# A change to a kernel

A Trainium2 kernel in Tile. Each change is traced through the code before it is run; then its result is given, and at the end why.

## The inputs

From the reference program:

~~~python
D_MODEL = 2048
BATCH = 1
SEQ = 512
DEPTH = 1
DEC_BATCH = 8
DEC_SEQ = 16
PAST_LEN = 512
CHUNK = 64
Q_BLOCK = 128
A_HEADS = 8
A_DK = 64
A_DV = 2 * A_DK
A_WIDTH = A_HEADS * A_DV
B_HEAD = 64
B_WIDTH = D_MODEL - A_WIDTH
B_HEADS = B_WIDTH // B_HEAD
W_RANK = 64
A_RANK = 64
G_RANK = 128
RW_COLS = 3 * B_WIDTH + W_RANK + A_RANK + G_RANK
RW_SPLITS = [B_WIDTH, 2 * B_WIDTH, 3 * B_WIDTH, 3 * B_WIDTH + W_RANK, 3 * B_WIDTH + W_RANK + A_RANK]
IN_COLS = 3 * A_WIDTH + RW_COLS
D_FF = 5632
FFN_CONV = 3
EPS = 1e-6
GN_EPS = 64e-5
kernel_name = 'hymba_diffattn_rwkv7_convffn_stream'
_first_inputs = setup_inputs
_narrow_inputs = setup_inputs
~~~

## The kernel

This version passes the check below. Parts that the changes do not touch are left out, as marked.

~~~python
import math
from contextlib import ExitStack
import concourse.bass as bass
import concourse.tile as tile
from concourse import mybir
from concourse._compat import with_exitstack
F32 = mybir.dt.float32
F16 = mybir.dt.float16
I32 = mybir.dt.int32
AF = mybir.ActivationFunctionType
ALU = mybir.AluOpType
AX = mybir.AxisListType
P = 128
D = 2048
KD = 16
TP = 512
NS = 8
TS = 16
T = TP + NS * TS
HN = ((0, 384), (384, 640))
HF = ((320, 640), (0, 320))
DFF = 5632
NPAIR = DFF // P
SECS = (6, 6, 6, 2, 6, 6, 6, 6)
HT = T // 2
NPE = 4
WS = 3
WF = 4
WH = 5
RING = 4
NE = 2
EPS = 1e-6
GN_EPS = 64e-5
SW = 64.0
SH = 16.0
INV = 1.0 / (SW * SH)
LAM_INIT = 0.8 - 0.6 * math.exp(-0.3 * 0)
C_DEC = math.exp(-0.5)
V_BADA = 0
V_GPM = 96
V_GPO = 112
V_GPF = 128
V_GPOF = 144
V_MU = 160
V_W0 = 186
V_A0 = 194
V_KK = 202
V_KA = 210
V_RK = 218
V_LNW = 226
V_LNB = 234
V_GSUB = 242
NV = V_GSUB + 1
C_BONE = 0
C_CEN = 128
C_MP = 256
C_MS = 320
C_SM = 384
C_DP = 386
C_DS = 450
C_SEL = 530
C_NEG = 539
C_LM = 795
C_E16 = 797
NC = 813
C_ID = NC
# ... lines 67 to 76 left out
    same = s[:, None] // 16 == t[None, :] // 16
# ... lines 78 to 96 left out
class Interleave:
    SLACK = 0.4
    class Task:
        def __init__(self, gen, prio, t):
            self.gen, self.prio, self.t, self.want, self.held, self.send = gen, prio, t, None, [], None
    def __init__(self):
        self.on = False
        self.clk = 0.0
        self.eng = {"A": 0.0, "V": 0.0}
        self.cur = None
        self.tasks = []
        self.mk = None
        self.busy_pump = False
    def start(self, banks):
        self.on = True
        self.free_at = {b: 0.0 for b in banks}
        self.pinned = set()
    def off(self):
        self.on = False
    def pe(self, cost):
        self.clk += cost
        if self.cur:
            self.cur.t = self.clk + 0.2
    def op(self, e, cost):
        s = max(self.eng[e], self.cur.t if self.cur else self.clk)
        self.eng[e] = s + cost
        if self.cur:
            self.cur.t = self.eng[e] + 0.12
    def wait(self, us):
        if self.cur:
            self.cur.t = max(self.cur.t, self.clk) + us
    def spawn(self, gen, prio, t=None):
        if t is None:
            t = self.cur.t if self.cur else self.clk
        self.tasks.append(self.Task(gen, prio, t))
        self.tasks.sort(key=lambda z: z.prio)
    def take(self):
        b = min((b for b in self.free_at if b not in self.pinned), key=lambda b: self.free_at[b])
        self.pinned.add(b)
        return b
    def unpin(self, b):
        self.pinned.discard(b)
        self.free_at[b] = self.cur.t if self.cur else self.clk
    def ready(self, z, now):
        w = z.want
        if callable(w):
            return w()
        if z.t + self.SLACK > now:
            return False
        n = w[1] if isinstance(w, tuple) else (w or 0)
        return n <= sum(1 for b, t in self.free_at.items() if b not in self.pinned and t + self.SLACK <= now)
    def resume(self, z):
        w, send = z.want, None
        if callable(w):
            z.t = max(z.t, self.clk)
        elif isinstance(w, tuple):
            send = [self.take() for _ in range(w[1])]
        elif w:
            bs = sorted((b for b in self.free_at if b not in self.pinned), key=lambda b: self.free_at[b])[:w]
            z.held = bs
            send = [self.mk(b) for b in bs]
            for b in bs:
                self.free_at[b] = 1e18
        prev, self.cur = self.cur, z
        z.t = max(z.t, self.clk)
        try:
            z.want = z.gen.send(send) if w is not None or send is not None else next(z.gen)
        except StopIteration:
            self.tasks.remove(z)
        for b in z.held:
            self.free_at[b] = z.t
        z.held = []
        self.cur = prev
    def pump(self):
        if not self.on or self.cur:
            return
        go = True
        while go:
            go = False
            for z in list(self.tasks):
                if self.ready(z, self.clk):
                    self.resume(z)
                    go = True
                    break
    def step(self):
        assert self.tasks
        self.pump()
        self.clk += 0.1
    def drain(self, cond):
        while not cond():
            self.step()
@with_exitstack
def layer_kernel(ctx: ExitStack, tc: tile.TileContext, xT, cT, vecs, consts, lamv, wada1, wada2,
# ... lines 190 to 193 left out
    def nm(s):
        uid[0] += 1
        return f"{s}_{uid[0]}"
    S = Interleave()
    MUL, ADD, SUB = ALU.mult, ALU.add, ALU.subtract
    def free(o):
        n = 1
        for d in o.shape[1:]:
            n *= d
        return n
    def mm(out, lhsT, rhs, start, stop):
        nc.tensor.matmul(out, lhsT, rhs, start=start, stop=stop, skip_group_check=True)
        n = free(out)
        if rhs.dtype == F16:
            S.pe(n / 2400 + 0.002)
        else:
            m = out.shape[0]
            S.pe(max(64, n) * 4 / 2400 / (4 if m <= 32 else 2 if m <= 64 else 1) + 0.005)
    def act(out, in_, func, scale=1.0, bias=0.0, accum=None):
        if accum is None:
            nc.scalar.activation(out, in_, func, scale=scale, bias=bias)
        else:
            nc.scalar.activation(out, in_, func, scale=scale, bias=bias, accum_out=accum)
        S.op("A", free(out) * 0.838e-3 + 0.09)
        if S.cur:
            S.cur.t += 0.13
    def tt(out, a, b, op):
        nc.vector.tensor_tensor(out, a, b, op)
        S.op("V", free(out) * 1.04e-3 + 0.07)
    def ts(out, a, s1, s2=None, op0=ALU.mult, op1=None):
        if op1 is None:
            nc.vector.tensor_scalar(out, a, s1, None, op0)
        else:
            nc.vector.tensor_scalar(out, a, s1, s2, op0, op1)
        S.op("V", free(out) * 0.55e-3 + 0.07)
    def stt(out, a, s, b, op0, op1):
        nc.vector.scalar_tensor_tensor(out, a, s, b, op0, op1)
        S.op("V", free(out) * 1.04e-3 + 0.07)
    def cpy(out, a, psum=False):
        nc.vector.tensor_copy(out, a)
        S.op("V", free(out) * (1.04e-3 if psum else 0.55e-3) + 0.07)
    def rec(out, a):
        nc.vector.reciprocal(out, a)
        S.op("V", free(out) * 6.5e-3 + 0.07)
    def rmax(out, a):
        nc.vector.reduce_max(out, a, axis=AX.X)
        S.op("V", free(a) * 1.04e-3 + 0.07)
    cp = ctx.enter_context(tc.tile_pool(name="cp", bufs=1))
    dr = ctx.enter_context(tc.tile_pool(name="dr", bufs=1, space=bass.MemoryType.DRAM))
    pp = ctx.enter_context(tc.tile_pool(name="pp", bufs=1, space=bass.MemoryType.PSUM))
    wp = ctx.enter_context(tc.tile_pool(name="wp", bufs=1))
    ap_ = ctx.enter_context(tc.tile_pool(name="ap", bufs=1))
    def bank(i):
        return pp.tile([P, 512], F32, tag=f"b{i}", name=nm("ps"))
    S.mk = bank
    class Rot:
        def __init__(self, ids):
            self.ids, self.i = ids, 0
        def __call__(self):
            b = bank(self.ids[self.i % len(self.ids)])
            self.i += 1
            return b
    ident = cp.tile([P, P], F32, name="ident")
    ones = cp.tile([P, P], F32, name="ones")
    ggm = cp.tile([P, KD, 9], F32, name="ggm")
    gsf = cp.tile([P, KD, 9], F32, name="gsf")
    shf = cp.tile([P, KD, 9], F32, name="shf")
    ggf = cp.tile([P, KD, 9], F32, name="ggf")
    mxd = [dr.tile([P, 2, T], F16, name=f"mxd{i}") for i in range(KD)]
    x1d = dr.tile([P, KD, T], F32, name="x1d")
    def split(hl, st, n):
        act(hl[:, 0, :n], st[:, :n], AF.Copy, scale=SW)
        stt(hl[:, 1, :n], st[:, :n], SW, hl[:, 0, :n], MUL, SUB)
    wpools = [(wp, WS)]
    def unit(src, n):
        st = wp.tile([P, 1024], F32, tag="ws", bufs=WS, name=nm("ws"))
        nc.sync.dma_start(st[:, :n], src)
        hl = wp.tile([P, 2, 1024], F16, tag="wh", bufs=WH, name=nm("wh"))
        split(hl, st, n)
        return hl
    def gstep(ps, it, rhs, n0, n1, first, last):
        hl, kk, k = it
        n = n1 - n0
        wh_, wl_ = hl[:, 0, kk * P:(kk + 1) * P], hl[:, 1, kk * P:(kk + 1) * P]
        rh, rl = rhs(k, 0, n0, n1), rhs(k, 1, n0, n1)
        mm(ps[:, :n], wh_, rh, first, False)
        mm(ps[:, :n], wh_, rl, False, False)
        mm(ps[:, :n], wl_, rh, False, last)
    def gemm(ps, order, rhs, n0, n1):
        for i, it in enumerate(order):
            gstep(ps, it, rhs, n0, n1, i == 0, i == len(order) - 1)
            S.pump()
    def rsqrt(out, src, pool, tag):
        shp = list(src.shape)
        y = pool.tile(shp, F32, tag=tag + "y", name=nm("rsy"))
        t = pool.tile(shp, F32, tag=tag + "t", name=nm("rst"))
        hx = pool.tile(shp, F32, tag=tag + "h", name=nm("rsh"))
        ts(t.bitcast(I32), src.bitcast(I32), 1, None, ALU.arith_shift_right)
        ts(y.bitcast(I32), t.bitcast(I32), -1, 0x5F3759DF, MUL, ADD)
        ts(hx, src, -0.5)
        for it in range(3):
            tt(t, y, y, MUL)
            tt(t, t, hx, MUL)
            stt(out if it == 2 else y, t, 1.5, y, ADD, MUL)
    def split_act(hl, src, n0, n1):
        act(hl[:, 0, n0:n1], src, AF.Copy)
        tt(hl[:, 1, n0:n1], src, hl[:, 0, n0:n1], SUB)
    def sv(ap2):
        return ap2.rearrange("p (s t) -> p s t", t=TS)
    def sb(v):
        return v.unsqueeze(2).broadcast_to([P, NS, TS])
    hT = ap_.tile([P, KD, 2, T], F16, tag="A", name="hT")
    def rh_h(k, part, n0, n1):
        return hT[:, k, part, n0:n1]
    START = (49, 48, 24, 32, 40)
    mix_pool = ctx.enter_context(ExitStack())
    mc = mix_pool.enter_context(tc.tile_pool(name="mc", bufs=1))
    cst = mc.tile([P, NC], F32, name="cst")
    vec = mc.tile([P, NV], F32, name="vec")
    cta = mc.tile([P, KD, 32], F32, name="cta")
    ssh = mc.tile([P, 26, NS], F32, name="ssh")
    sho = mc.tile([P, 26, 9], F32, name="sho")
    w0h = mc.tile([P, 8], F32, name="w0h")
    a0h = mc.tile([P, 8], F32, name="a0h")
    nkk_v = mc.tile([P, 8], F32, name="nkk_v")
    ka2 = mc.tile([P, 8], F32, name="ka2")
    kb2 = mc.tile([P, 8], F32, name="kb2")
    gsub = mc.tile([P, 1], F32, name="gsub")
    lam = mc.tile([P, 1], F32, name="lam")
    dpl = mc.tile([P, 64], F32, name="dpl")
    dsl = mc.tile([P, 80], F32, name="dsl")
    lpa = mix_pool.enter_context(tc.tile_pool(name="lpa", bufs=1))
    def ext_tile():
        return lpa.tile([P, 1 + TP + NS * (TS + 1)], F32, tag="ext", bufs=3, name=nm("ext"))
    def ext_s(e):
        return e[:, 1 + TP:].rearrange("p (s t) -> p s t", t=TS + 1)
    def ext_mix(pool, e, idx, tag):
        es = ext_s(e)
        x = pool.tile([P, T], F32, tag=tag, name=nm(tag))
# ... lines 333 to 344 left out
    with ExitStack() as sx:
        sp = sx.enter_context(tc.tile_pool(name="sp", bufs=1))
        cin = sp.tile([P, KD, 9], F32, name="cin")
        gsm = sp.tile([P, KD, 9], F32, name="gsm")
        shm = sp.tile([P, KD, 9], F32, name="shm")
        lam_in = sp.tile([P, 4, 64], F32, name="lam_in")
        xs = [sp.tile([P, T], F32, name=f"x_{j}") for j in range(KD)]
# ... lines 352 to 361 left out
        cth = sp.tile([P, KD, 9], F32, name="cth")
# ... lines 363 to 365 left out
        acc = sp.tile([P, T], F32, name="sqs")
        for j in range(KD):
            sq = acc if j == 0 else sp.tile([P, T], F32, tag="sq", bufs=3, name=nm("sq"))
# ... lines 369 to 374 left out
        ms = sp.tile([P, 5], F32, name="ms")
        rs = sp.tile([P, 5], F32, name="rs")
        ts(ms, stb[:, 0:5], 1.0 / D, EPS, MUL, ADD)
        rsqrt(rs, ms, sp, "rq")
        rb = sp.tile([P, T], F32, name="rb")
        for n0, n1 in HN:
# ... lines 381 to 384 left out
        b1 = sp.tile([P, KD], F32, name="b1")
        g16 = sp.tile([P, KD], F32, name="g16")
# ... lines 387 to 395 left out
        for j in range(KD):
# ... lines 397 to 400 left out
            for a in range(4):
                w = sp.tile([P, 1024], F32, tag="wa", bufs=8, name=nm("wa"))
# ... lines 403 to 406 left out
            asb = sp.tile([P, 256], F32, tag="asb", bufs=2, name=nm("asb"))
# ... lines 408 to 413 left out
            xn = sp.tile([P, T], F32, tag="xn", bufs=2, name=nm("xn"))
            tt(xn, xs[j], rb, MUL)
            hf = sp.tile([P, T], F32, tag="hf", bufs=2, name=nm("hf"))
# ... lines 417 to 436 left out
        lpr = sp.tile([P, 2, 64], F32, name="lpr")
        lsm = sp.tile([P, 2], F32, name="lsm")
        tt(lpr, lam_in[:, 0:4:2, :], lam_in[:, 1:4:2, :], MUL)
        nc.vector.reduce_sum(lsm, lpr, axis=AX.X)
        act(lsm, lsm, AF.Exp)
        stt(lam, lsm[:, 0:1], LAM_INIT, lsm[:, 1:2], ADD, SUB)
        lco = sp.tile([P, 2], F32, name="lco")
        lam1 = sp.tile([P, 1], F32, name="lam1")
# ... lines 445 to 461 left out
    lp = mix_pool.enter_context(tc.tile_pool(name="lp", bufs=1, reuse_waits="tile"))
# ... lines 463 to 466 left out
    fl = set()
    tq = lpa.tile([P, 256], F32, name="tq")
    tpb = bank(4)
    nc.tensor.matmul(tpb[:, 0:128], ident, ident, start=True, stop=True)
    nc.tensor.matmul(tpb[:, 128:256], ident, ident, start=True, stop=True)
    nc.vector.transpose(out=tq[0:32, 0:256], in_=tpb[32:64, 0:256])
    nc.vector.transpose(out=tq[32:64, 0:256], in_=tpb[96:128, 0:256])
    nc.vector.transpose(out=tq[64:96, 0:128], in_=ident[0:32, 0:128])
    nc.vector.transpose(out=tq[64:96, 128:256], in_=ident[64:96, 0:128])
    nc.scalar.activation(tq[96:128, 0:128], tpb[0:32, 0:128], AF.Copy)
    nc.scalar.activation(tq[96:128, 128:256], tpb[64:96, 0:128], AF.Copy)
    nc.gpsimd.dma_start(yT[:, 0, 0:256], tq)
    def in_chunk(ci, evac):
        us = [unit(winT[ci, :, u * 1024:(u + 1) * 1024], 1024) for u in range(2)]
        order = [(us[k // 8], k % 8, k) for k in range(KD)]
        for h, (n0, n1) in enumerate(HN):
            ps = gb()
            gemm(ps, order, rh_h, n0, n1)
            evac(h, n0, n1, ps)
    def rw_in(ci):
        e = ext_tile()
        def ev(h, n0, n1, ps):
            if h == 0:
                act(e[:, 1:385], ps[:, 0:384], AF.Copy, scale=INV)
            else:
                act(e[:, 385:513], ps[:, 0:128], AF.Copy, scale=INV)
                act(ext_s(e)[:, :, 1:TS + 1], sv(ps[:, 128:256]), AF.Copy, scale=INV)
        in_chunk(ci, ev)
        return e
    HS = (slice(0, 64), slice(64, 128))
    HB = (slice(0, 32), slice(64, 96))
    HK = (slice(32, 64), slice(96, 128))
    HB16 = (slice(0, 16), slice(64, 80))
    NB = 10
    wrow = lp.tile([P, 20], F32, name="wrow")
    nc.vector.memset(wrow, 1.0)
    zer = lp.tile([P, T], F32, tag="pts", name="zer")
    nc.vector.memset(zer, 0.0)
    tds = [dr.tile([2 * NB, 32, 2, 32], F32, name=f"td{i}") for i in range(2)]
# ... lines 506 to 508 left out
    v32 = lambda z: z.rearrange("p (b t) -> p b t", t=32)
    segs = {}
    def on_halves(pst, fn):
        for (n0, n1), ps in zip(HN, pst):
            fn(ps[:, :n1 - n0], n0, n1)
    class Seg:
        def __init__(self):
            self.AR = lp.tile([P, NB, 64], F32, tag="AR", bufs=2, name=nm("AR"))
            self.GB = lp.tile([P, NB, 128], F32, tag="GB", bufs=2, name=nm("GB"))
            self.VT = lp.tile([P, NB, 64], F32, tag="VT", bufs=2, name=nm("VT"))
    def rwkv(c, er, ek, ev):
# ... lines 520 to 529 left out
        wl = lp.tile([P, 256], F32, tag="lora", bufs=2, name=nm("lora"))
        nc.sync.dma_start(wl, lora[c])
        L0 = lp.tile([P, T], F32, tag="L0", name=nm("L0"))
        L1 = lp.tile([P, T], F32, tag="L1", name=nm("L1"))
        th = lp.tile([P, T], F32, tag="th", name=nm("th"))
        nk = lp.tile([P, T], F32, tag="nk", name=nm("nk"))
        t2 = lp.tile([P, T], F32, tag="t2", name=nm("t2"))
        dcol = lp.tile([P, 24], F32, tag="dcol", bufs=2, name=nm("dcol"))
        bo = lp.tile([P, T], F32, tag="bo", bufs=2, name=nm("bo"))
        S.wait(3.0)
        pst = yield 2
        on_halves(pst, lambda ps, n0, n1: mm(ps, wl[0:64, 0:P], tw[0:64, n0:n1], True, True))
        on_halves(pst, lambda ps, n0, n1: act(L1[:, n0:n1], ps, AF.Tanh, scale=0.5, bias=w0h[:, c:c + 1]))
        pst = yield 2
# ... lines 544 to 547 left out
        cur, nxt = L1, L0
# ... lines 549 to 561 left out
        sq = lp.tile([P, T], F32, tag="t2", name=nm("sq"))
# ... lines 563 to 577 left out
        def bonus():
            pst = yield 2
            on_halves(pst, lambda ps, n0, n1: mm(ps, cst[:, C_BONE:C_BONE + P], t2[:, n0:n1], True, True))
            on_halves(pst, lambda ps, n0, n1: tt(bo[:, n0:n1], xv[:, n0:n1], ps, MUL))
            fl.add(("bonus", c))
        S.spawn(bonus(), 1)
        S.spawn(chain(c, wl, dcol, bo), 0)
        for s in range(2):
# ... lines 586 to 588 left out
            AR, GB, VT = sg_.AR, sg_.GB, sg_.VT
            BT = lp.tile([P, NB, 64], F32, tag="BT", name=nm("BT"))
# ... lines 591 to 604 left out
            pst = yield 2
# ... lines 606 to 612 left out
            gd = dr.tile([2 * NB, 32, 32], F32, tag="gd", bufs=2, name=nm("gd"))
# ... lines 614 to 645 left out
    def inverse(c, s, gd):
        GB, VT = segs[c, s].GB, segs[c, s].VT
        td = tds[s]
        S.wait(4.0)
        yield 0
        AU = lp.tile([4 * NB, 16, 16], F32, tag="AU", bufs=2, name=nm("AU"))
        TU = lp.tile([4 * NB, 2, 16, 16], F32, tag="TU", bufs=2, name=nm("TU"))
# ... lines 653 to 655 left out
        X = TU[:, 0]
        tuf = TU.rearrange("p u t j -> p (u t j)")
        nc.gpsimd.memset(tuf, 0.0)
        nc.gpsimd.memset(tuf[:, 0:256:17], 1.0)
        S.wait(4.0)
        yield 0
        for k in range(15):
            n, m = 15 - k, k + 1
            tm = lp.tile([4 * NB, 64], F32, tag="fs", bufs=2, name=nm("fs"))
# ... lines 665 to 668 left out
        cpy(TU[:, 1], X.rearrange("p t j -> p j t"))
# ... lines 670 to 673 left out
        S.wait(4.0)
        yield 0
        for h in range(2):
            nc.sync.dma_start(VT[HB[h]], td[NB * h:NB * h + NB].rearrange("b t u j -> t b (u j)"))
        S.wait(4.0)
        yield 0
        ps, = yield 1
        UT = lp.tile([P, NB, 16], F32, tag="UT", name=nm("UT"))
# ... lines 682 to 687 left out
        ps, = yield 1
# ... lines 689 to 694 left out
        pst = yield 2
# ... lines 696 to 703 left out
    def first(sg_, i, pc, rhs_s, w):
        N = 64 * w
        def vrep(h):
            v = sg_.VT[HK[h], i, :]
            return v if w == 1 else v.unsqueeze(1).broadcast_to([32, w, 64])
        for h in range(2):
            mm(pc[HB[h], 0:N], sg_.AR[HS[h], i, 0:32], rhs_s(h), True, False)
        for h in range(2):
            mm(pc[HK[h], 0:N], ident[HK[h], HK[h]], vrep(h), True, True)
        for h in range(2):
            mm(pc[HB[h], 0:N], sg_.GB[HK[h], i, 0:32], vrep(h), False, True)
    def streams(c, ys, dcol):
        sn = lp.tile([P, NS, 64], F32, tag="sn", name=nm("sn"))
        nc.sync.dma_start(sn, wkv0[c])
        yield lambda: ("seg", c, 1) in fl
        sg_ = segs[c, 1]
        GB, AR = sg_.GB, sg_.AR
        for q in range(4):
            b = 6 + q
            pc, = yield 1
            first(sg_, b, pc, lambda h: sn[HS[h], 2 * q:2 * q + 2, :], 2)
            XV = lp.tile([P, 128], F32, tag="XVs", name=nm("XVs"))
            tt(XV.rearrange("p (w v) -> p w v", v=64), pc[:, 0:128].rearrange("p (w v) -> p w v", v=64),
               cst[:, C_SM:C_SM + 2].unsqueeze(2).broadcast_to([P, 2, 64]), MUL)
            pc, = yield 1
            for h in range(2):
                mm(pc[HS[h], 0:128], GB[HS[h], b, 64:128], XV[HS[h], :], True, True)
            for h in range(2):
                mm(pc[HS[h], 128:160], XV[HS[h], 0:64], GB[HS[h], b, 32:64], True, False)
            for h in range(2):
                mm(pc[HS[h], 128:160], XV[HS[h], 64:128], GB[HS[h], b, 32:64], False, False)
            for i in range(2):
                for h in range(2):
                    mm(pc[HS[h], 128 + 16 * i:144 + 16 * i], sn[HS[h], 2 * q + i, :],
                       AR[HS[h], b, 32 + 16 * i:48 + 16 * i], False, i == 1)
            for i in range(2):
                stt(sn[:, 2 * q + i, :], sn[:, 2 * q + i, :], dcol[:, 16 + 2 * q + i:17 + 2 * q + i],
                    pc[:, 64 * i:64 * i + 64], MUL, ADD)
            act(ys[:, TP + 32 * q:TP + 32 * q + 32], pc[:, 128:160], AF.Copy)
        nc.gpsimd.dma_start(wkvs[c], sn)
        fl.add(("streams", c))
    def chain(c, wl, dcol, bo):
        if c:
            yield lambda: ("chain", c - 1) in fl and ("streams", c - 1) in fl
        if c > 1:
            yield lambda: ("out", c - 2) in fl
        ys = lp.tile([P, T], F32, tag="ys", bufs=2, name=nm("ys"))
        S.spawn(streams(c, ys, dcol), 1)
        St = lp.tile([P, 64], F32, tag="S", bufs=3, name=nm("S"))
        nc.gpsimd.memset(St, 0.0)
        yield lambda: ("seg", c, 0) in fl
        yi, = yield ("pin", 1)
        yb = bank(yi)
        for b in range(16):
# ... lines 758 to 761 left out
            sg_ = segs[c, s]
            GB, AR = sg_.GB, sg_.AR
            pc, = yield 1
            first(sg_, i, pc, lambda h: St[HS[h], :], 1)
            XV = lp.tile([P, 64], F32, tag="XV", bufs=2, name=nm("XV"))
            cpy(XV, pc[:, 0:64], psum=True)
            pc, = yield 1
            for h in range(2):
                mm(pc[HS[h], 0:64], GB[HS[h], i, 64:128], XV[HS[h], :], True, True)
            S2 = lp.tile([P, 64], F32, tag="S", bufs=3, name=nm("S"))
            stt(S2, St, dcol[:, b:b + 1], pc[:, 0:64], MUL, ADD)
            t_chain = S.cur.t
            for h in range(2):
                mm(yb[HS[h], 32 * b:32 * b + 32], XV[HS[h], :], GB[HS[h], i, 32:64], b == 0, False)
            for h in range(2):
                mm(yb[HS[h], 32 * b:32 * b + 32], St[HS[h], :], AR[HS[h], i, 32:64], False, True)
            S.cur.t = t_chain
            St = S2
        S.cur.t = max(S.cur.t, S.clk + 0.2)
        act(ys[:, 0:TP], yb, AF.Copy)
        S.unpin(yi)
# ... lines 783 to 788 left out
        pst = yield 2
        on_halves(pst, lambda ps, n0, n1: mm(ps, cst[:, C_CEN:C_CEN + P], ys[:, n0:n1], True, True))
        sq = lp.tile([P, T], F32, tag="t3", name=nm("sqy"))
        on_halves(pst, lambda ps, n0, n1: act(sq[:, n0:n1], ps, AF.Square))
        on_halves(pst, lambda ps, n0, n1: act(ys[:, n0:n1], ps, AF.Copy))
        vp, = yield 1
        for i in range(5):
            mm(vp[:, 2 * i:2 * i + 2], sq[:, i * P:(i + 1) * P], cst[:, C_BONE:C_BONE + P:64], True, True)
        vs = lp.tile([P, 10], F32, tag="vs", name=nm("vs"))
        vr = lp.tile([P, 10], F32, tag="vr", name=nm("vr"))
        ts(vs, vp[:, 0:10], 1.0 / 64, GN_EPS, MUL, ADD)
        rsqrt(vr, vs, lp, "vq")
        for n0, n1 in HN:
            ps, = yield 1
            for i in range(n0 // P, n1 // P):
                for h in range(2):
                    mm(ps[HS[h], i * P - n0:(i + 1) * P - n0],
                       vr[:, 2 * i + h:2 * i + h + 1].broadcast_to([P, 64]), ident, True, True)
            tt(ys[:, n0:n1], ys[:, n0:n1], ps[:, :n1 - n0], MUL)
        act(ys, ys, AF.Identity, scale=vec[:, V_LNW + c:V_LNW + c + 1], bias=vec[:, V_LNB + c:V_LNB + c + 1])
        tt(ys, ys, bo, ADD)
        pst = yield 2
# ... lines 811 to 813 left out
        hl = lp.tile([P, T], F32, tag="t3", name=nm("hl")).bitcast(F16).rearrange("p (u t) -> p u t", u=2)
# ... lines 815 to 817 left out
    qbd = [lp.tile([P, NS, 32], F32, name=f"qbd{i}") for i in range(2)]
    for z in qbd:
        nc.vector.memset(z, 0.0)
    def softmax(s_ps, n, pt, D_out, dmask, extra):
        mx = lp.tile([P, 2], F32, tag="mx", bufs=3, name=nm("mx"))
        sm = lp.tile([P, 2], F32, tag="sm", bufs=3, name=nm("sm"))
# ... lines 824 to 833 left out
        ts(D_out, dmask, sm[:, 0:1])
        S.wait(0.7)
    def sub_norm(osb, n, tag):
        ssq = lp.tile([P, n], F32, tag="ssq" + tag, name=nm("ssq"))
        rr = lp.tile([P, n], F32, tag="rr" + tag, name=nm("rr"))
        for i in range(n):
            jk = lp.tile([P, P], F32, tag="jk" + tag, name=nm("jk"))
# ... lines 841 to 844 left out
        for i in range(n):
            dg = lp.tile([P, P], F32, tag="dga" + tag, bufs=2, name=nm("dga"))
            ts(dg, ident, rr[:, i:i + 1])
            dgs.append(dg)
        S.wait(0.7)
        return dgs
    ring_src = [src for h in range(8) for g in range(2)
                for src in [ckT[h, 4 * g + i] for i in range(4)] + [cvN[h, g, k] for k in range(4)]]
    ring = []
    def ring_fill(n):
        if n < len(ring_src):
            z = lp.tile([P, 512], F32, tag="ckv", bufs=RING, name=nm("ckv"))
            src = ring_src[n]
            nc.sync.dma_start(z if len(src.shape) == 2 else z.rearrange("p (i d) -> p i d", d=P), src)
            ring.append((z, max(S.clk, S.cur.t if S.cur else 0.0) + 4.0))
    for n in range(RING):
        ring_fill(n)
    def attn_streams(h, qb, kT, vtk):
        osb = lp.tile([P, 2, P], F32, tag="osbs", name=nm("osbs"))
        for g in range(2):
# ... lines 865 to 876 left out
            nw = lp.tile([P, P], F32, tag="nw", name=nm("nw"))
            tt(nw, sp2[:, 0:P], cst[:, C_NEG + g * P:C_NEG + (g + 1) * P], ADD)
            pt = lp.tile([P, T], F32, tag="pts", name=nm("pts"))
            Dm = lp.tile([P, 80], F32, tag="Dms", name=nm("Dms"))
# ... lines 881 to 885 left out
            aT = lp.tile([P, 5, 80], F32, tag="aTs", name=nm("aTs"))
# ... lines 887 to 902 left out
        tp, = yield 1
        for i in range(2):
            mm(tp[:, i * P:(i + 1) * P], osb[:, i, :], dgs[i], True, True)
        om = lp.tile([P, NS * TS], F32, tag="oms", name=nm("oms"))
        act(sv(om), tp[:, 0:256].rearrange("p (s t) -> p s t", t=32)[:, :, 0:16], AF.Copy, scale=gsub[:, 0:1])
        hl = lp.tile([P, 2, NS * TS], F16, tag="hls", name=nm("hls"))
# ... lines 909 to 911 left out
    def attn_prompt(h, g, osb, qT, kT, vtk):
        for q in range(g, 8, 2):
# ... lines 914 to 917 left out
            pt = lp.tile([P, 512], F32, tag=f"ptp{g}", name=nm("ptp"))
            Dm = lp.tile([P, 64], F32, tag=f"Dmp{g}", name=nm("Dmp"))
# ... lines 920 to 925 left out
            aT = lp.tile([P, 4, 64], F32, tag=f"aTp{g}", name=nm("aTp"))
# ... lines 927 to 938 left out
    def attn_prompt_end(h, osb):
        yield lambda: ("apq", h, 0) in fl and ("apq", h, 1) in fl
        om = ext_tile() if h == ALT else lp.tile([P, T], F32, tag="vT", name=nm("om"))
# ... lines 942 to 947 left out
        hl = lp.tile([P, TP], F32, tag="ptp0", name=nm("hlp")).bitcast(F16).rearrange("p (u t) -> p u t", u=2)
# ... lines 949 to 952 left out
    ALT = 6
    def attention(h, qb, qT, kT, vT):
        if h:
            yield lambda: attended(h - 1)
        vtk = lp.tile([P, 5, P], F32, tag="vtk", name=nm("vtk"))
# ... lines 958 to 962 left out
        osb = lp.tile([P, 4, P], F32, tag="osbp", name=nm("osbp"))
# ... lines 964 to 968 left out
    def attn_in(h):
# ... lines 970 to 972 left out
        else:
            qT = lp.tile([P, TP], F32, tag="qT", name=nm("qT"))
            kT = lp.tile([P, T], F32, tag="kT", name=nm("kT"))
            vT = lp.tile([P, T], F32, tag="vT", name=nm("vT"))
        def ev_q(hf, n0, n1, ps):
            if hf == 0:
                act(qT[:, 0:384], ps[:, 0:384], AF.Copy, scale=INV)
            else:
                act(qT[:, 384:512], ps[:, 0:128], AF.Copy, scale=INV)
                for m in range(2):
                    act(qb[HS[m], :, 16 * m:16 * m + 16], sv(ps[HS[m], 128:256]), AF.Copy, scale=INV)
        def ev_to(dst):
            def f(hf, n0, n1, ps):
                act(dst[:, n0:n1], ps[:, :n1 - n0], AF.Copy, scale=INV)
            return f
# ... lines 988 to 994 left out
    def ada():
        for i, out, g_off, kind in comps:
            acc = lp.tile([P, 512], F32, tag="acc", name=nm("acc"))
            for k in range(KD):
                ws = []
                for u in range(2):
                    w = wp.tile([P, 1024], F32, tag="ws", bufs=WS, name=nm("wa"))
                    nc.sync.dma_start(w, wada2[i, k, u])
                    ws.append(w)
                S.wait(6.0)
                ab, = yield 1
                for u in range(2):
# ... lines 1007 to 1011 left out
                else:
                    tt(acc, acc, ab, ADD)
                S.wait(3.0)
                yield 0
            tp, = yield 1
# ... lines 1017 to 1045 left out
    mt = ap_.tile([P, KD, 2, T], F16, tag="A", name="mt")
    there = [k for k in range(KD) if ("out", k - 8) in fl or ("as", k) in fl and ("ap", k) in fl]
    KORD = there + [k for k in range(KD) if k not in there]
    NT = len(there)
    def rh_m(k, part, n0, n1):
        return mt[:, k, part, n0:n1]
    def out_units(j):
        us = [unit(woutT[j, :, u * 1024:(u + 1) * 1024], 1024) for u in range(2)]
        return [(us[k // 8], k % 8, k) for k in KORD]
    def load_mt(ks):
        for k in ks:
            nc.sync.dma_start(mt[:, k], mxd[k])
# ... lines 1058 to 1064 left out
        n0, n1 = HF[hf]
# ... lines 1066 to 1077 left out
    hp = ctx.enter_context(tc.tile_pool(name="hp", bufs=1, reuse_waits="tile"))
    FB = hp.tile([P, 7, 8, 2, HT], F16, tag="B", name="FB")
    op_pool = ctx.enter_context(ExitStack())
    op = op_pool.enter_context(tc.tile_pool(name="op", bufs=1, reuse_waits="tile"))
    mo = op.tile([P, KD, T], F32, name="mo")
    class SumSq:
        def __init__(self, pool, tags=("qa", "sq", "rbt"), ps=None):
            self.pool, self.acc, self.tags, self.ps, self.n = pool, None, tags, ps, 0
        def add(self, src):
            first = self.acc is None and self.ps is None
            sq = self.pool.tile([P, HT], F32, tag=self.tags[not first], bufs=2, name=nm("sq"))
            act(sq, src, AF.Square)
            if self.ps is not None:
                return sq
            if first:
                self.acc = sq
            else:
                nc.gpsimd.tensor_tensor(self.acc, self.acc, sq, ADD)
        def sum(self, sq, first, last):
            for i in range(5):
                mm(self.ps[0:64, i:i + 1], sq[:, 64 * i:64 * i + 64], ones[:, 0:1], first and i == 0, last)
        def rstd(self, ps=None):
            if self.ps is None:
                self.ps = ps
                self.sum(self.acc, True, True)
            rs = self.pool.tile([64, 5], F32, tag="rs", bufs=2, name=nm("rs"))
            ms = self.pool.tile([64, 5], F32, tag="ms", bufs=2, name=nm("ms"))
            ts(ms, self.ps[0:64, 0:5], 1.0 / D, EPS, MUL, ADD)
            rsqrt(rs, ms, self.pool, "nq")
            return rs
        def rows(self, ps, rs):
            for i in range(5):
                mm(ps[:, 64 * i:64 * i + 64], rs[:, i:i + 1].broadcast_to([64, P]), ident[0:64, 0:64], True, True)
            rb = self.pool.tile([P, HT], F32, tag=self.tags[2], bufs=2, name=nm("rbt"))
            act(rb, ps[:, :HT], AF.Copy)
            return rb
    def gate_add(out, src, res, gg, n0, n1):
        p1 = min(n1, TP) - n0
        stt(out[:, 0:p1], src[:, 0:p1], gg[:, 0:1], res[:, 0:p1], MUL, ADD)
        if n1 > TP:
            tt(sv(src[:, p1:n1 - n0]), sv(src[:, p1:n1 - n0]), sb(gg[:, 1:9]), MUL)
            tt(out[:, p1:n1 - n0], src[:, p1:n1 - n0], res[:, p1:n1 - n0], ADD)
    def form(i, k, src):
        split_act(FB[:, i, k], src, 0, HT)
    def post_mix(hf, sums):
        n0, n1 = HF[hf]
        xts = []
        def xload(j):
            xts.append(op.tile([P, HT], F32, tag="xt", bufs=8, name=nm("xt")))
            nc.sync.dma_start(xts[-1], xT[:, j, n0:n1])
        for j in range(6):
            xload(j)
        S.wait(2.0)
        yield 0
        ps, = yield 1
        rs = sums.rstd(ps)
        ps, = yield 1
# ... lines 1135 to 1141 left out
        for j in range(KD):
# ... lines 1143 to 1155 left out
            if j % 2:
                yield 0
        S.wait(2.0)
        yield 0
        if hf:
# ... lines 1161 to 1165 left out
        ps, = yield 1
        rb = sums.rows(ps, rs)
        t0 = S.cur.t
# ... lines 1169 to 1212 left out
        S.cur.t = max(S.eng["A"], S.eng["V"])
        yield 0
        fl.add(("h2", 0))
    def parts(k):
        (a0, a1), (b0, b1) = HF
        return mo[:, k, a0:a1], mo[:, k, b0:b1], mo[:, 8 + k, b0:b1], shf[:, k, 0:1], shf[:, 8 + k, 0:1]
    dsh = op.tile([P, 8], F32, name="dsh")
    tt(dsh, shf[:, 8:16, 0], shf[:, 0:8, 0], SUB)
    sums = [SumSq(op) for _ in HF]
    def out_done(j, hf, ps):
        n0, n1 = HF[hf]
        act(mo[:, j, n0:n1], ps[:, :HT], AF.Copy, scale=INV)
        sums[hf].add(mo[:, j, n0:n1])
    for hf, (n0, n1) in enumerate(HF):
# ... lines 1227 to 1235 left out
    for hf, (n0, n1) in enumerate(HF):
# ... lines 1237 to 1245 left out
    def product(ps, hl, i, first, last):
        for k in range(8):
            gstep(ps, (hl, k, k), lambda k, part, n0, n1: FB[:, i, k, part, :], 0, HT, first and k == 0, last and k == 7)
            S.pump()
    def wload(ci, u):
        st = wtile()
        nc.sync.dma_start(st, wupT[ci, :, u * 1024:(u + 1) * 1024])
        return st
    def wsplit(st):
        hl = wp.tile([P, 2, 1024], F16, tag="wh", bufs=WH, name=nm("wh"))
        split(hl, st, 1024)
        return hl
    def wtile():
        uid[1] += 1
        pool, bufs = wpools[uid[1] % len(wpools)]
        return pool.tile([P, 1024], F32, tag="ws", bufs=bufs, name=nm("ws"))
    ea = ap_.tile([P, NPE, 4, HT], F32, tag="A", name="ea")
# ... lines 1263 to 1265 left out
    def next_unit():
        if loads:
            hls.append(wsplit(wload(*loads.pop(0))))
        return hls.pop(0)
# ... lines 1270 to 1274 left out
        ps = pg[gv]
# ... lines 1276 to 1281 left out
        ps = pg[gv]
# ... lines 1283 to 1290 left out
    fp = ctx.enter_context(tc.tile_pool(name="fp", bufs=1, reuse_waits="tile"))
    wpools += [(fp, WF), (fp, WF), (wp, WS), (fp, WF), (wp, WS), (fp, WF)]
    cwv = fp.tile([P, 264], F32, name="cwv")
    nc.sync.dma_start(cwv, cwT)
    EW = 2 + TP + NS * (TS + 2)
    ZW = EW - 2
    fb = Rot([2, 3, 4, 5, 6, 7, 0, 1])
    PS = TP - HT
    def half(t):
        return fp.tile([P, HT], F32, tag=t, bufs=2, name=nm(t))
    def up_pair(m, e1, e2):
        def to_first(fn, e):
            fn(e[:, 2 + HT:2 + TP], slice(0, PS), lambda z: z)
            fn(e[:, 2 + TP:].rearrange("p (s t) -> p s t", t=TS + 2)[:, :, 2:TS + 2], slice(PS, HT), sv)
# ... lines 1305 to 1340 left out
    for si, npair in enumerate(SECS):
        acts = []
        hist = fp.tile([P, 2, 6, 2 * NS], F32, tag="hist", bufs=1, name=nm("hist"))
        last2 = fp.tile([P, 2, 6, 2 * (NS + 1)], F32, tag="last2", bufs=1, name=nm("last2"))
        for gv in range(2):
            nc.sync.dma_start(hist[:, gv, 0:npair, :], chist[:, 44 * gv + m0:44 * gv + m0 + npair, :])
        for m in range(npair):
            es2 = []
            for gv in range(2):
                e = fp.tile([P, EW], F32, tag="fe", bufs=3, name=nm("fe"))
# ... lines 1351 to 1356 left out
            for gv, e in enumerate(es2):
# ... lines 1358 to 1362 left out
                zt = fp.tile([P, EW], F32, tag="z", bufs=3, name=nm("z"))
# ... lines 1364 to 1372 left out
            ah = fp.tile([P, 2, T], F16, tag="act", bufs=7, name=nm("act"))
# ... lines 1374 to 1381 left out
        def down_units(j):
            st = wtile()
            n = npair * P
            nc.sync.dma_start(st[:, :n], wdnT[j, :, m0 * P:m0 * P + n])
            hl = wp.tile([P, 2, 1024], F16, tag="wh", bufs=WH, name=nm("wh"))
            split(hl, st, n)
            return [(hl, k, k) for k in range(npair)]
        f = f or ap_.tile([P, KD, T], F32, tag="A", name="f")
# ... lines 1390 to 1399 left out
        else:
            x1 = hp.tile([P, KD, T], F32, tag="B", name="x1")
# ... lines 1402 to 1447 left out
    lora = asc(np.stack([wa_, f("w_g2").reshape(P, 8, P)], 2).transpose(1, 0, 2, 3).reshape(8, P, 256))
# ... lines 1449 to 1455 left out
_OUTS = [("yT", (P, KD, T)), ("kTo", (8, P, T)), ("vTo", (8, P, T)), ("wkvp", (8, P, 64)),
# ... lines 1457 to 1462 left out
    vr = o["vTo"].transpose(2, 0, 1)
# ... lines 1464 to 1467 left out
    return tuple(asc(z) for z in (
        y[:TP].reshape(1, TP, D), y[TP:].reshape(NS, TS, D),
        kr[:TP].reshape(1, 1, TP, 8, P), vr[:TP].reshape(1, 1, TP, 8, P),
        wp_, sh[0:1].reshape(1, 1, -1), cv[0:1].reshape(1, 1, 2, -1),
        kr[TP:].reshape(1, NS, TS, 8, P), vr[TP:].reshape(1, NS, TS, 8, P),
        ws_, sh[1:].reshape(1, NS, -1), cv[1:].reshape(1, NS, 2, -1)))
def kernel(**inputs):
# ... lines 1475 to 1482 left out
    for name, a in lay.items():
        arrays[f"in_{name}"] = a
        args.append(nc.dram_tensor(f"in_{name}", a.shape, _mybir.dt.from_np(a.dtype), kind="ExternalInput").ap())
    for name, shape in _OUTS:
        args.append(nc.dram_tensor(f"out_{name}", shape, _mybir.dt.float32, kind="ExternalOutput").ap())
# ... lines 1488 to 1492 left out
~~~

## The check

Each version is built for the chip and then run in the instruction-level simulator with its race detector on. The run must end, and the outputs must be finite and agree with the reference within bounds. A version can fail by a data race, a semaphore race, a deadlock, NaN or inf, wrong values, a read of memory that it has not written, or a refusal by the build. The simulator fills memory that was never written with NaN and refuses most reads of bytes that still belong to an earlier tile. Tile gives a tile its slot at its first write; tiles of one tag take their slots in the order in which the code first writes them, while other ready work may be reordered; a deadlock over slots is found when the kernel is built. The race detector takes semaphore waits and drains, with what follows from them, as order. Queue order serves between TensorE's matmuls and transposes, except in the row-tile case below; on another engine it does not order a compute instruction's write after an earlier compute instruction's read, whatever the distance. It also counts as data races, when nothing orders them, two engines on one PSUM bank and 32-partition quadrant, reads included; two matmuls from different row tiles of one tiling mode into one bank and quadrant; and two Pool instructions in which different Q7 cores both read or both write the same 16 partitions, the cores being counted from each operand's start partition. A wait on an engine's compute instruction covers its earlier compute instructions. Most reads of SBUF or PSUM bytes last written under another tensor's name are refused, padding included.

## Change 1, to the kernel above

~~~diff
--- before.py
+++ after.py
@@ -27,6 +27,9 @@
 WS = 3
 WF = 4
 WH = 5
+YI = 4
+YG = 1
+YS = 0
 RING = 4
 NE = 2
 EPS = 1e-6
@@ -95,7 +98,7 @@
     c[:, C_E16:C_E16 + 16] = (p % 32)[:, None] == np.arange(16)[None, :]
     return c
 class Interleave:
-    SLACK = 0.4
+    SLACK = (0.1, 0.1, 0.1, 0.1)
     class Task:
         def __init__(self, gen, prio, t):
             self.gen, self.prio, self.t, self.want, self.held, self.send = gen, prio, t, None, [], None
@@ -141,10 +144,11 @@
         w = z.want
         if callable(w):
             return w()
-        if z.t + self.SLACK > now:
+        slack = self.SLACK[z.prio]
+        if z.t + slack > now:
             return False
         n = w[1] if isinstance(w, tuple) else (w or 0)
-        return n <= sum(1 for b, t in self.free_at.items() if b not in self.pinned and t + self.SLACK <= now)
+        return n <= sum(1 for b, t in self.free_at.items() if b not in self.pinned and t + slack <= now)
     def resume(self, z):
         w, send = z.want, None
         if callable(w):
@@ -238,6 +242,12 @@
     def rmax(out, a):
         nc.vector.reduce_max(out, a, axis=AX.X)
         S.op("V", free(a) * 1.04e-3 + 0.07)
+    def rsum(out, a):
+        nc.vector.reduce_sum(out, a, axis=AX.X)
+        S.op("V", free(a) * 1.04e-3 + 0.07)
+    def tp(out, a):
+        nc.vector.transpose(out=out, in_=a)
+        S.op("V", free(out) * 1.04e-3 + 0.07)
     cp = ctx.enter_context(tc.tile_pool(name="cp", bufs=1))
     dr = ctx.enter_context(tc.tile_pool(name="dr", bufs=1, space=bass.MemoryType.DRAM))
     pp = ctx.enter_context(tc.tile_pool(name="pp", bufs=1, space=bass.MemoryType.PSUM))
@@ -465,17 +475,6 @@
     S.start([2, 3, 4, 5, 6, 7])
     gb = Rot([0, 1])
     fl = set()
-    tq = lpa.tile([P, 256], F32, name="tq")
-    tpb = bank(4)
-    nc.tensor.matmul(tpb[:, 0:128], ident, ident, start=True, stop=True)
-    nc.tensor.matmul(tpb[:, 128:256], ident, ident, start=True, stop=True)
-    nc.vector.transpose(out=tq[0:32, 0:256], in_=tpb[32:64, 0:256])
-    nc.vector.transpose(out=tq[32:64, 0:256], in_=tpb[96:128, 0:256])
-    nc.vector.transpose(out=tq[64:96, 0:128], in_=ident[0:32, 0:128])
-    nc.vector.transpose(out=tq[64:96, 128:256], in_=ident[64:96, 0:128])
-    nc.scalar.activation(tq[96:128, 0:128], tpb[0:32, 0:128], AF.Copy)
-    nc.scalar.activation(tq[96:128, 128:256], tpb[64:96, 0:128], AF.Copy)
-    nc.gpsimd.dma_start(yT[:, 0, 0:256], tq)
     def in_chunk(ci, evac):
         us = [unit(winT[ci, :, u * 1024:(u + 1) * 1024], 1024) for u in range(2)]
         order = [(us[k // 8], k % 8, k) for k in range(KD)]
@@ -507,7 +506,7 @@
         nc.gpsimd.dma_start(z.rearrange("b (q t) u j -> (b q) (t u j)", q=4), zer[0:8 * NB, 0:512])
     v16 = lambda z: z.rearrange("p (b t) -> p b t", t=16)
     v32 = lambda z: z.rearrange("p (b t) -> p b t", t=32)
-    segs = {}
+    segs, ytks = {}, {}
     def on_halves(pst, fn):
         for (n0, n1), ps in zip(HN, pst):
             fn(ps[:, :n1 - n0], n0, n1)
@@ -602,6 +601,8 @@
             tt(BT[:, :, 0:32], v32(th[:, tk]), v32(Rc[:, tk]), MUL)
             tt(BT[:, :, 32:64], v32(xk[:, tk]), v32(Rc[:, tk]), MUL)
             tt(AR[:, :, 32:64], v32(xr[:, tk]), v32(Dc[:, tk]), MUL)
+            if YS:
+                yield 0
             pst = yield 2
             for i in range(NB):
                 for h in range(2):
@@ -648,8 +649,10 @@
         td = tds[s]
         S.wait(4.0)
         yield 0
-        AU = lp.tile([4 * NB, 16, 16], F32, tag="AU", bufs=2, name=nm("AU"))
-        TU = lp.tile([4 * NB, 2, 16, 16], F32, tag="TU", bufs=2, name=nm("TU"))
+        if c or s:
+            yield lambda: ("inv", 2 * c + s - 1) in fl
+        AU = lp.tile([4 * NB, 16, 16], F32, tag="AU", name=nm("AU"))
+        TU = lp.tile([4 * NB, 2, 16, 16], F32, tag="TU", name=nm("TU"))
         for d in range(2):
             o = slice(16 * d, 16 * d + 16)
             nc.sync.dma_start(AU[2 * NB * d:2 * NB * d + 2 * NB], gd[:, o, o])
@@ -666,11 +669,14 @@
             tt(tv, X[:, k:k + 1, 0:m].broadcast_to([4 * NB, n, m]),
                AU[:, k, k + 1:16].unsqueeze(2).broadcast_to([4 * NB, n, m]), MUL)
             tt(X[:, k + 1:16, 0:m], X[:, k + 1:16, 0:m], tv, ADD)
+            if k % YI == YI - 1:
+                yield 0
         cpy(TU[:, 1], X.rearrange("p t j -> p j t"))
         for d in range(2):
             o = slice(16 * d, 16 * d + 16)
             for u in range(2):
                 nc.sync.dma_start(td[:, o, u, o], TU[2 * NB * d:2 * NB * d + 2 * NB, u])
+        fl.add(("inv", 2 * c + s))
         S.wait(4.0)
         yield 0
         for h in range(2):
@@ -701,110 +707,129 @@
             for h in range(2):
                 act(GB[HB[h], 5 * u:5 * u + 5, 32:128], pst[u][HB[h], 0:480].rearrange("p (b k) -> p b k", k=96), AF.Copy)
         fl.add(("seg", c, s))
-    def first(sg_, i, pc, rhs_s, w):
-        N = 64 * w
-        def vrep(h):
-            v = sg_.VT[HK[h], i, :]
-            return v if w == 1 else v.unsqueeze(1).broadcast_to([32, w, 64])
+    QH = tuple(slice(32 * q, 32 * q + 32) for q in range(4))
+    def first(sg_, i, pc, rhs_s, rhs_v, start):
         for h in range(2):
-            mm(pc[HB[h], 0:N], sg_.AR[HS[h], i, 0:32], rhs_s(h), True, False)
+            mm(pc[HS[h]], sg_.AR[HS[h], i, :], rhs_s(h), start, False)
         for h in range(2):
-            mm(pc[HK[h], 0:N], ident[HK[h], HK[h]], vrep(h), True, True)
-        for h in range(2):
-            mm(pc[HB[h], 0:N], sg_.GB[HK[h], i, 0:32], vrep(h), False, True)
-    def streams(c, ys, dcol):
+            mm(pc[HB[h]], sg_.GB[HK[h], i, 0:32], rhs_v(h), False, True)
+    def streams(c, dcol):
         sn = lp.tile([P, NS, 64], F32, tag="sn", name=nm("sn"))
         nc.sync.dma_start(sn, wkv0[c])
-        yield lambda: ("seg", c, 1) in fl
-        sg_ = segs[c, 1]
-        GB, AR = sg_.GB, sg_.AR
+        yield lambda: ("seg", c, 1) in fl and ("yt", c) in fl
+        ytk, sg_ = ytks[c], segs[c, 1]
+        GB, VT = sg_.GB, sg_.VT
+        XV = lp.tile([P, 4, 2, 64], F32, tag="XVs", name=nm("XVs"))
+        msk = cst[:, C_SM:C_SM + 2]
+        m4 = msk.unsqueeze(1).unsqueeze(3).broadcast_to([P, 4, 2, 64])
+        vrep = VT[:, 6:10, :].unsqueeze(2).broadcast_to([P, 4, 2, 64])
+        pi = yield ("pin", 2)
+        pc, p2 = [bank(i).rearrange("p (q w v) -> p q w v", q=4, w=2) for i in pi]
         for q in range(4):
-            b = 6 + q
-            pc, = yield 1
-            first(sg_, b, pc, lambda h: sn[HS[h], 2 * q:2 * q + 2, :], 2)
-            XV = lp.tile([P, 128], F32, tag="XVs", name=nm("XVs"))
-            tt(XV.rearrange("p (w v) -> p w v", v=64), pc[:, 0:128].rearrange("p (w v) -> p w v", v=64),
-               cst[:, C_SM:C_SM + 2].unsqueeze(2).broadcast_to([P, 2, 64]), MUL)
-            pc, = yield 1
+            first(sg_, 6 + q, pc[:, q], lambda h: sn[HS[h], 2 * q:2 * q + 2, :], lambda h: vrep[HK[h], q], q == 0)
+        for h in range(2):
+            nc.gpsimd.tensor_tensor(XV[HK[h]], vrep[HK[h]], m4[HK[h]], MUL)
+            tt(XV[HB[h]], pc[HB[h]], m4[HB[h]], MUL)
+        S.wait(1.0)
+        yield 0
+        for q in range(4):
             for h in range(2):
-                mm(pc[HS[h], 0:128], GB[HS[h], b, 64:128], XV[HS[h], :], True, True)
+                mm(p2[HS[h], q], GB[HS[h], 6 + q, 64:128], XV[HS[h], q], q == 0, True)
+        tt(sn, sn, dcol[:, 16:24].unsqueeze(2).broadcast_to([P, NS, 64]), MUL)
+        tt(sn, sn, p2.rearrange("p q w v -> p (q w) v"), ADD)
+        t1 = S.cur.t
+        for q in range(4):
             for h in range(2):
-                mm(pc[HS[h], 128:160], XV[HS[h], 0:64], GB[HS[h], b, 32:64], True, False)
-            for h in range(2):
-                mm(pc[HS[h], 128:160], XV[HS[h], 64:128], GB[HS[h], b, 32:64], False, False)
-            for i in range(2):
-                for h in range(2):
-                    mm(pc[HS[h], 128 + 16 * i:144 + 16 * i], sn[HS[h], 2 * q + i, :],
-                       AR[HS[h], b, 32 + 16 * i:48 + 16 * i], False, i == 1)
-            for i in range(2):
-                stt(sn[:, 2 * q + i, :], sn[:, 2 * q + i, :], dcol[:, 16 + 2 * q + i:17 + 2 * q + i],
-                    pc[:, 64 * i:64 * i + 64], MUL, ADD)
-            act(ys[:, TP + 32 * q:TP + 32 * q + 32], pc[:, 128:160], AF.Copy)
+                mm(pc[HK[h], q], GB[HS[h], 6 + q, 32:64], XV[HS[h], q], False, True)
+        tm = lp.tile([P, 4, 64], F32, tag="ytm", name=nm("ytm"))
+        ts(tm, pc[:, :, 1], msk[:, 1:2])
+        for h in range(2):
+            stt(ytk[QH[2 + h], 6:10, :], pc[HK[h], :, 0], msk[HK[h], 0:1], tm[HK[h]], MUL, ADD)
+        for i in pi:
+            S.unpin(i)
         nc.gpsimd.dma_start(wkvs[c], sn)
         fl.add(("streams", c))
     def chain(c, wl, dcol, bo):
         if c:
             yield lambda: ("chain", c - 1) in fl and ("streams", c - 1) in fl
-        if c > 1:
-            yield lambda: ("out", c - 2) in fl
-        ys = lp.tile([P, T], F32, tag="ys", bufs=2, name=nm("ys"))
-        S.spawn(streams(c, ys, dcol), 1)
+        S.spawn(streams(c, dcol), 1)
         St = lp.tile([P, 64], F32, tag="S", bufs=3, name=nm("S"))
         nc.gpsimd.memset(St, 0.0)
         yield lambda: ("seg", c, 0) in fl
-        yi, = yield ("pin", 1)
-        yb = bank(yi)
         for b in range(16):
             s, i = divmod(b, NB)
             if i == 0 and s:
                 fl.add(("cs", c, 0))
                 yield lambda: ("seg", c, 1) in fl
+            if b % 8 == 0:
+                yi, = yield ("pin", 1)
+                yb = bank(yi).rearrange("p (b v) -> p b v", v=64)
+            else:
+                yield 0
             sg_ = segs[c, s]
-            GB, AR = sg_.GB, sg_.AR
-            pc, = yield 1
-            first(sg_, i, pc, lambda h: St[HS[h], :], 1)
-            XV = lp.tile([P, 64], F32, tag="XV", bufs=2, name=nm("XV"))
-            cpy(XV, pc[:, 0:64], psum=True)
-            pc, = yield 1
+            GB, VT = sg_.GB, sg_.VT
+            pc = yb[:, b % 8, :]
+            first(sg_, i, pc, lambda h: St[HS[h], :], lambda h: VT[HK[h], i, :], b % 8 == 0)
+            t0 = S.cur.t
+            cpy(VT[HB[0], i, :], pc[HB[0]], psum=True)
+            t1, S.cur.t = S.cur.t, t0
+            act(VT[HB[1], i, :], pc[HB[1]], AF.Copy)
+            S.cur.t = max(t1, S.cur.t)
+            p2, = yield 1
             for h in range(2):
-                mm(pc[HS[h], 0:64], GB[HS[h], i, 64:128], XV[HS[h], :], True, True)
+                mm(p2[HS[h], 0:64], GB[HS[h], i, 64:128], VT[HS[h], i, :], True, True)
             S2 = lp.tile([P, 64], F32, tag="S", bufs=3, name=nm("S"))
-            stt(S2, St, dcol[:, b:b + 1], pc[:, 0:64], MUL, ADD)
+            stt(S2, St, dcol[:, b:b + 1], p2[:, 0:64], MUL, ADD)
             t_chain = S.cur.t
             for h in range(2):
-                mm(yb[HS[h], 32 * b:32 * b + 32], XV[HS[h], :], GB[HS[h], i, 32:64], b == 0, False)
-            for h in range(2):
-                mm(yb[HS[h], 32 * b:32 * b + 32], St[HS[h], :], AR[HS[h], i, 32:64], False, True)
+                mm(pc[HK[h]], GB[HS[h], i, 32:64], VT[HS[h], i, :], False, True)
             S.cur.t = t_chain
             St = S2
-        S.cur.t = max(S.cur.t, S.clk + 0.2)
-        act(ys[:, 0:TP], yb, AF.Copy)
-        S.unpin(yi)
+            if b % 8 == 7:
+                if b == 7:
+                    if c:
+                        yield lambda: ("gn", c - 1) in fl
+                    ytks[c] = ytk = lp.tile([P, 10, 64], F32, tag="ytk", name=nm("ytk"))
+                    fl.add(("yt", c))
+                    parts = ((0, 8, 0, 0),)
+                else:
+                    parts = ((0, 2, 0, 8), (2, 8, 2, 0))
+                S.cur.t = max(S.cur.t, S.clk + 0.2)
+                t_chain = S.cur.t
+                for b0, b1, q, o in parts:
+                    for h in range(2):
+                        act(ytk[QH[q + h], o:o + b1 - b0, :], yb[HK[h], b0:b1, :], AF.Copy)
+                S.unpin(yi)
+                S.cur.t = t_chain
         nc.gpsimd.dma_start(wkvp[c], St)
         fl.add(("chain", c))
         yield lambda: ("streams", c) in fl
         fl.add(("cs", c, 1))
         if c:
             yield lambda: ("out", c - 1) in fl
-        pst = yield 2
-        on_halves(pst, lambda ps, n0, n1: mm(ps, cst[:, C_CEN:C_CEN + P], ys[:, n0:n1], True, True))
-        sq = lp.tile([P, T], F32, tag="t3", name=nm("sqy"))
-        on_halves(pst, lambda ps, n0, n1: act(sq[:, n0:n1], ps, AF.Square))
-        on_halves(pst, lambda ps, n0, n1: act(ys[:, n0:n1], ps, AF.Copy))
-        vp, = yield 1
-        for i in range(5):
-            mm(vp[:, 2 * i:2 * i + 2], sq[:, i * P:(i + 1) * P], cst[:, C_BONE:C_BONE + P:64], True, True)
+        ytk = ytks[c]
+        sq = lp.tile([P, T], F32, tag="t3", name=nm("sqy")).rearrange("p (b v) -> p b v", v=64)
         vs = lp.tile([P, 10], F32, tag="vs", name=nm("vs"))
         vr = lp.tile([P, 10], F32, tag="vr", name=nm("vr"))
-        ts(vs, vp[:, 0:10], 1.0 / 64, GN_EPS, MUL, ADD)
+        rsum(vs, ytk)
+        ts(vs, vs, -1.0 / 64)
+        tt(ytk, ytk, vs.unsqueeze(2).broadcast_to([P, 10, 64]), ADD)
+        act(sq, ytk, AF.Square)
+        if YG:
+            yield 0
+        rsum(vs, sq)
+        ts(vs, vs, 1.0 / 64, GN_EPS, MUL, ADD)
         rsqrt(vr, vs, lp, "vq")
-        for n0, n1 in HN:
-            ps, = yield 1
-            for i in range(n0 // P, n1 // P):
-                for h in range(2):
-                    mm(ps[HS[h], i * P - n0:(i + 1) * P - n0],
-                       vr[:, 2 * i + h:2 * i + h + 1].broadcast_to([P, 64]), ident, True, True)
-            tt(ys[:, n0:n1], ys[:, n0:n1], ps[:, :n1 - n0], MUL)
+        if YG:
+            yield 0
+        tt(ytk, ytk, vr.unsqueeze(2).broadcast_to([P, 10, 64]), MUL)
+        ys = lp.tile([P, T], F32, tag="ys", name=nm("ys"))
+        for q in range(4):
+            for u in range(2):
+                tp(v32(ys[QH[2 * (q % 2) + u], 320 * (q // 2):320 * (q // 2) + 320]), ytk[QH[q], :, 32 * u:32 * u + 32])
+            if YG:
+                yield 0
+        fl.add(("gn", c))
         act(ys, ys, AF.Identity, scale=vec[:, V_LNW + c:V_LNW + c + 1], bias=vec[:, V_LNB + c:V_LNB + c + 1])
         tt(ys, ys, bo, ADD)
         pst = yield 2
~~~

### Trace

1. Hunks in order.
- Constants `YI`, `YG`, `YS`. `SLACK` becomes a tuple indexed by `z.prio`. Helpers `rsum` and `tp` are added.
- The `tq`/`tpb` block is removed (bank 4, a store to `yT`).
- `ytks` is added, and an `if YS` yield that is off.
- `inverse`: `AU` and `TU` go to one slot, with an `("inv", …)` flag and yields.
- `first`: one 64-column matmul on `AR`, then a 32-row one on `GB`/`VT`.
- `streams`: two pinned banks, `XV` [P,4,2,64], Pool products, `ytm`, writes to `ytk`.
- `chain`: `yb` is 8 blocks of 64 columns, X goes into `VT[HB]`, there is one `ytk`, norm along the free dim, 32x32 transposes into `ys` (one slot).

2. Scheduler. `self.SLACK[z.prio]` needs priorities 0 to 3. Printed spawns use 0 and 1; other spawns are left out. `yield ("pin", 2)` makes `resume` send a two-element list, which `pi` takes. Printed pins at once: one for `chain`, two for `streams`, out of six banks. By the printed pins three remain, and the printed requests ask for at most two. By the printed lines a wait for banks therefore ends.

3. Does a local `tp` hide the helper? `tp, = yield 1` in `attn_streams` and `ada` is local to those generators. `chain` prints no assignment to `tp`; its lines 811 to 813 are left out.

4. `inverse` on single slots. (0,0) runs freely; (0,1) waits for flag 0; (1,0) for flag 1; the last, (7,1), for flag 14. Each flag is added after the DMAs that read `TU` have been written, so the next first write of `AU`/`TU` follows the last use in code order. Inverses are therefore serial. Could a third `gd` be written before the first is read? `Seg` tiles have two slots, and `("cs", c, 0)` is added only after `("seg", c, 0)`. The wait in `rwkv` is left out, so this is not settled on an unseen line.

5. `first` in the chain, b = 0. `pc = yb[:, 0, :]`. The start matmul covers `HS[0]` (quadrants 0, 1) and `HS[1]` (2, 3): the bank's bits are cleared in all four and set on columns 0-63. The `GB` matmul adds into `HB`, quadrants 0 and 2. Later `GB[..., 32:64]` by `VT[HS]` adds into `HK`, quadrants 1 and 3.
At b = 3, `start` is False and columns 192-255 have clear bits, so the `AR` matmul overwrites and the rest add, as the Trainium skill's PSUM page states. b = 8 starts a newly pinned bank. b = 15 uses columns 448-511, ending at 2 KiB.

6. Row tiles. `AR` uses 64-row tiles; `GB[HK]` uses 32-row tiles at rows 32 and 96. Into quadrant 0 go a 64-row tile at row 0 and a 32-row tile at row 32, which are different modes. Within one mode the h = 0 and h = 1 tiles write different quadrants. No pair meets the check's row-tile condition.

7. X now goes into `VT[HB]`. Old `XV` was `pc` with `HB` = X and `HK` = v, the latter through `ident`. Now `VT[HK]` already holds v and `cpy`/`act` fill `VT[HB, i]`. `inverse` used `VT[HB]` for its `td` data, but `chain` waits for `("seg", c, s)`, added at the end of `inverse`, so code order puts those reads first and Tile orders by bytes. `cpy` reads quadrant 0 and `act` quadrant 2, so the two engines do not collide even if they overlap.

8. `streams`. `pc[:, q]` is [P,2,64]; four take 512 columns, one bank. Only q = 0 starts, in both halves; q = 1..3 overwrite clear bits. `rhs_v` gives [32,2,64] with a zero step, a matching moving operand. `XV[HK]` comes from Pool, `XV[HB]` from VectorE: all 128 partitions are written before `p2` reads them. The final `ts` reads all of `pc[:, :, 1]`, all written.
The old `sn` is read by `first` before `tt(sn, sn, …)`. The added output mask picks w by token parity, in place of 16-column slices. `C_SM` masked the same rows of `XV` before, so it can serve the `HK` rows if it repeats per 32 partitions, as that use requires.

9. Legality. The Pool operands `XV`, `vrep`, `m4` are all SBUF, each starting at 32 or 96. `m4` has three free dims [0,4],[1,2],[0,64]. VectorE `tt` has one PSUM input. In the `stt` into `ytk[QH[2 + h]]`, in0 is PSUM, `tm` and `msk` share quadrant 1 or 3, and only the output moves. The two-SBUF-input hang condition has no case here.

10. Do the Pool products race? `XV[HK[0]]` is served by cores 0 and 1 counted from partition 32; `XV[HK[1]]` by cores 0 and 1 from 96. They touch disjoint partitions. The next c repeats the same cores on the same bytes. Pool's other printed compute here is memsets of `tuf` and `St`, starting at 0, where core 2 writes partitions 32-39 of `tuf` and 32-47 of `St`.
If the check counts partitions irrespective of bytes, a `tuf` memset of another inverse near `XV` could conflict. The `wkvs` DMA on Pool's queue waits for `sn`, hence for `XV`, which orders a later `St` memset that follows it. A `tuf` memset written during `S.wait(1.0)` has no such line. Read as an access to the same memory, there is no pair. This stays the open risk.

11. `ytk` coverage. b = 7: `(0, 8, 0, 0)` fills `QH[0]`, `QH[1]` blocks 0-7. b = 15: blocks 8, 9 of the same, then `QH[2]`, `QH[3]` blocks 0-5. `streams` fills 6-9 of `QH[2]`, `QH[3]`. All 4 x 10 blocks are written. `streams` waits for `("yt", c)`, so the tile exists.

12. Waits in a circle? Chain c at b = 7 waits for `("gn", c-1)`. That needs `("streams", c-1)`, already required for chain c to start, then `("out", c-2)`, which comes from chain c-2. Nothing in chain c-1 needs chain c. `ys` and `t3` are written after `("out", c-1)`; `ytk` of c after the last transpose of c-1. Slots are free in code order.

13. Norm and transposes. Mean and variance over 64 values along the free dim replace the `C_CEN`/`C_BONE` products; `vs` gets -1/64, then 1/64 and `GN_EPS`. For q = 3, u = 1: `ytk[96:128, :, 32:64]` goes to `ys[96:128, 320:640]`, head 1, upper values, last 320 tokens. For q = 2, u = 0 it goes to `ys[0:32, 320:640]`. The removed block's transposes already crossed quadrants in fp32 and built. Ten 32x32 blocks keep their place.

14. Space per partition: freed are `tq` 1024, `XV` 512, `ys` 2560, `AU` 1024, `TU` 2048 = 7168 bytes. Added are `XVs` 1536, `ytm` 1024, `ytk` 2560 = 5120. The total shrinks.

15. Weighing: no certain fault follows from the printed lines. The riskiest new access is the overwrite of `VT[HB]`, closed by `("seg", c, s)`; the Pool products at partitions 32 and 96 leave a possible data race. The forecast is a pass, with a data race as the nearest alternative.

Verdict before the run: it passes the check (chance of passing: 64 in 100).

### Result

The version passed the check.

## Why change 1 passed

A near version deadlocked:

~~~text
DeadlockException: Deadlock detected!
Tile TU_343_2538 (needed by I-2541, InstMemset from kernel.py::658) is waiting for a slot of tag 'TU' of pool 'lp' (bufs=1); all of that tag's slots are held by TU_274_2174.
Tile sn_664_4489 (needed by I-4490, InstDMACopy from kernel.py::714) is waiting for a slot of tag 'sn' of pool 'lp' (bufs=1); all of that tag's slots are held by sn_236_1995.
Tile lora_788_5176 (needed by I-5177, InstDMACopy from kernel.py::529) is waiting for a slot of tag 'lora' of pool 'lp' (bufs=2); all of that tag's slots are held by lora_189_1611, lora_473_3202.
[cut]
~~~

From that version to this one:

~~~diff
--- before.py
+++ after.py
@@ -28,6 +28,6 @@
 WF = 4
 WH = 5
-YI = 2
-YG = 0
+YI = 4
+YG = 1
 YS = 0
 RING = 4
@@ -99,5 +99,5 @@
     return c
 class Interleave:
-    SLACK = 0.4
+    SLACK = (0.1, 0.1, 0.1, 0.1)
     class Task:
         def __init__(self, gen, prio, t):
@@ -145,8 +145,9 @@
         if callable(w):
             return w()
-        if z.t + self.SLACK > now:
+        slack = self.SLACK[z.prio]
+        if z.t + slack > now:
             return False
         n = w[1] if isinstance(w, tuple) else (w or 0)
-        return n <= sum(1 for b, t in self.free_at.items() if b not in self.pinned and t + self.SLACK <= now)
+        return n <= sum(1 for b, t in self.free_at.items() if b not in self.pinned and t + slack <= now)
     def resume(self, z):
         w, send = z.want, None
@@ -649,4 +650,6 @@
         S.wait(4.0)
         yield 0
+        if c or s:
+            yield lambda: ("inv", 2 * c + s - 1) in fl
         AU = lp.tile([4 * NB, 16, 16], F32, tag="AU", name=nm("AU"))
         TU = lp.tile([4 * NB, 2, 16, 16], F32, tag="TU", name=nm("TU"))
@@ -674,4 +677,5 @@
             for u in range(2):
                 nc.sync.dma_start(td[:, o, u, o], TU[2 * NB * d:2 * NB * d + 2 * NB, u])
+        fl.add(("inv", 2 * c + s))
         S.wait(4.0)
         yield 0
~~~

The easiest break is in `inverse`. `AU` and `TU` drop to one slot, while the loop gains `if k % YI == YI - 1:` with `yield 0`, so a second inverse could be traced between two steps of the first.

The rule is the stated Tile one: a tile gets its slot at its first write, and tiles of one tag are first written in code order. The near version has the one slot and the yields, but no `("inv", …)` wait. Its message shows the memset I-2541 of `TU_343_2538` waiting while `TU_274_2174` holds the only slot.

A likely cycle runs through tag `fs`. The second inverse's `tm` tiles need its `TU`. The first inverse's later `tm` tiles come behind them in code order, and `TU_274_2174` is not released until those steps are done. The message does not print this link. The `sn` and `lora` waits are likely downstream.

Here `yield lambda: ("inv", 2 * c + s - 1) in fl` stands before both allocations, and `fl.add(("inv", 2 * c + s))` follows the `td` DMAs, the last printed uses of `TU`. So at most one inverse is between its first write and those DMAs. `YI`, `YG` and `SLACK` also differ between the versions, but both yield inside the loop. The kernel before the change had two slots and no printed yield in that loop.

On a chip. No chip run of this version is shown, and a pass in the simulator leaves that open.

The trace in hindsight. Step 4 decided it: it found the flag, its place after the DMAs and the resulting serial order, though it did not say that the new yields inside the loop make the flag necessary. Its sentence "Inverses are therefore serial" is too wide: the flag is added before the end of `inverse`, so the next inverse may start while the rest of the earlier one is still being traced. Step 15 ranked another access, the overwrite of `VT[HB]`, as the riskiest.

Step 8 is false in "picks w by token parity": the removed slices `32 + 16 * i:48 + 16 * i` show that w goes with the 16-token half of a 32-token block. Step 9's "only the output moves" holds for h = 0 alone: for h = 1, `HK[1]` and `QH[3]` are the same partitions, 96 to 127.

The pass settles, for this run, the doubt of step 10 about Pool products beside `tuf` memsets, and the unsettled `gd` order of step 4. Steps 3, 4 and 8 touch left-out lines: 811 to 813, the wait in `rwkv`, and the definition of `C_SM`. The space sums in step 14, 7168 and 5120 bytes, recount correctly.

To carry over. When a tag is cut to one slot and its generator gains yields between the tile's first write and last use, check that a flag set after the last use holds back the next instance's first write.
